# A change to a kernel

A Trainium2 kernel in raw Bass. Each change is traced through the code before it is run; then its result is given, and at the end why.

## The inputs

From the reference program:

~~~python
D_MODEL = 2048
BATCH = 1
SEQ = 256
DEPTH = 1
D_RNN = 2048
RNN_HEADS = 16
RNN_BLOCK = D_RNN // RNN_HEADS
CONV_WIDTH = 4
LRU_C = 8.0
MLA_HEADS = 16
Q_LORA = 512
KV_LORA = 512
QK_NOPE = 128
QK_ROPE = 64
V_HEAD = 128
ROPE_THETA = 10000.0
Q_BLOCK = 128
PEER_HEADS = 8
N_KEYS = 128
N_EXPERTS = N_KEYS * N_KEYS
D_KEY = 256
PEER_TOPK = 16
PEER_CHUNK = 128
DN_ALPHA = (2.0 * DEPTH) ** 0.25
DN_BETA = (8.0 * DEPTH) ** -0.25
LN_EPS = 1e-5
RMS_EPS = 1e-6
IN_WIDTHS = (D_RNN, D_RNN, Q_LORA, KV_LORA, QK_ROPE, D_MODEL, D_MODEL)
IN_COLS = sum(IN_WIDTHS)
IN_SPLITS = tuple(int(v) for v in np.cumsum(IN_WIDTHS)[:-1])
kernel_name = "hybrid_rglru_mla_peer_deepnorm_adaln"
~~~

The reference program's inputs, by name, type and shape:

~~~text
x: float32 [1, 256, 2048]
c: float32 [1, 2048]
positions: int32 [1, 256]
w_ada: float32 [1, 2048, 12288]
b_ada: float32 [1, 12288]
w_in: float32 [1, 2048, 9280]
conv_w: float32 [1, 4, 2048]
conv_b: float32 [1, 2048]
w_rg_a: float32 [1, 16, 128, 128]
b_rg_a: float32 [1, 2048]
w_rg_x: float32 [1, 16, 128, 128]
b_rg_x: float32 [1, 2048]
rg_lambda: float32 [1, 2048]
w_rnn_out: float32 [1, 2048, 2048]
q_norm_g: float32 [1, 512]
w_uq: float32 [1, 512, 3072]
kv_norm_g: float32 [1, 512]
w_ukv: float32 [1, 512, 4096]
w_mla_out: float32 [1, 2048, 2048]
w_o: float32 [1, 2048, 2048]
ln1_g: float32 [1, 2048]
ln1_b: float32 [1, 2048]
peer_wq: float32 [1, 2048, 2048]
peer_keys: float32 [1, 2, 128, 128]
peer_u: float32 [1, 16384, 2048]
peer_v: float32 [1, 16384, 2048]
ln2_g: float32 [1, 2048]
ln2_b: float32 [1, 2048]
~~~

## The kernel

This version passes the check below. Parts that the changes do not touch are left out, as marked.

~~~python
import math
from contextlib import ExitStack
import numpy as np
import concourse.bass as bass
from concourse import mybir
F32 = mybir.dt.float32
F32R = mybir.dt.float32r
U32 = mybir.dt.uint32
I32 = mybir.dt.int32
ALU = mybir.AluOpType
ACT = mybir.ActivationFunctionType
AX_X = mybir.AxisListType.X
P = 128
D = 2048
S = 256
NT = S // P
KT = D // P
# ... lines 18 to 22 left out
PH, NK, TOPK = 8, 128, 16
# ... lines 24 to 27 left out
GELU_C, GELU_S = 0.044715, 2.0 * math.sqrt(2.0 / math.pi)
# ... lines 29 to 33 left out
UNIT = 2048
RING = 4
B_QC, B_KVC, B_XR, B_G, B_G2, B_RNN, B_MLA, B_O, B_WQ, B_END = 0, 1, 2, 10, 12, 18, 22, 26, 30, 34
# ... lines 37 to 39 left out
GROUP = 4
FRONT, ARENA = 20480, 32520
K_ID, K_MASK, K_ROT, K_IOTA, K_INVF, K_ONES, K_END = 0, 128, 512, 640, 656, 657, 785
# ... lines 43 to 66 left out
def layouts(a):
    w_in, w_ada = a["w_in"][0], a["w_ada"][0]
    first = w_ada[:, :2 * D].reshape(2, RING, 2, P, 2, 4, 512).transpose(5, 0, 1, 3, 2, 4, 6)
# ... lines 70 to 74 left out
    out = {
# ... lines 76 to 81 left out
        "w_uqr": uq[:, :, :, NOPE:].transpose(1, 0, 2, 3).reshape(P, LT * HEADS * ROPE),
        "w_uq_h": uq[:, :, :, :NOPE].transpose(2, 1, 0, 3).reshape(HEADS * P, LT * NOPE),
        "w_uk_h": ukv[:, :, :, :NOPE].transpose(2, 1, 0, 3).reshape(HEADS * P, LT * NOPE),
        "w_uv_p": ukv[:, :, :, NOPE:].reshape(LT, P, HEADS // 2, 2 * VH).transpose(2, 1, 0, 3).reshape(HEADS // 2 * P, LT * 2 * VH),
        "w_rg": gates.transpose(1, 0, 3, 2, 4).reshape(4 * 2 * P, 4 * P),
        "keysT": a["peer_keys"][0].transpose(2, 0, 1).reshape(P, 2 * NK),
# ... lines 88 to 95 stand in the diff
    def __init__(self, eng, sem):
        self.eng, self.sem, self.base, self.n = eng, sem, 0, 0
    def do(self, ins):
        ins.then_inc(self.sem, 1)
        self.n += 1
        return ins
    def wait(self):
        self.eng.wait_ge(self.sem, self.base + self.n)
    def enter(self, i, first, per):
        self.kept, self.per = self.base + self.n, per
        self.base, self.n = i * per + (self.kept - first * per), 0
    def leave(self, rounds):
        assert self.n == self.per, (self.n, self.per)
        self.base, self.n = self.kept + rounds * self.per, 0
def build(nc, t, out):
    with ExitStack() as ctx:
        def sem(name):
            return ctx.enter_context(nc.semaphore(name))
        with nc.sbuf_tensor("front", [P, FRONT], F32) as front, nc.sbuf_tensor("arena", [P, ARENA], F32) as arena:
# ... lines 115 to 118 left out
        ps = ctx.enter_context(nc.psum_tensor("ps", [P, 8, 512], F32))
        R_RING, R_MODS, R_PADA = 0, 8192, 16384
        R_HT, R_WORK, R_HG, R_G, R_OT, R_SM = 0, 4096, 14336, 18432, 26624, 30720
        def at(off, n):
            return arena[:, off:off + n]
        def infront(off, n):
            return front[:, off:off + n]
# ... lines 126 to 128 left out
        def small(n):
            sm[0] += n
            assert sm[0] <= ARENA
            return sm[0] - n
        ring = [infront(R_RING + UNIT * s, UNIT) for s in range(RING)]
        ring3 = [r.rearrange("p (t c) -> p t c", t=4) for r in ring]
        mods = [infront(R_MODS + D * i, D) for i in range(4)]
        pada = [infront(R_PADA + D * i, D) for i in range(2)]
# ... lines 137 to 142 left out
        ident = cst[:, K_ID:K_ID + P]
# ... lines 144 to 160 left out
        o_bn = [small(24) for _ in range(NT)]
        bn6 = [at3(o, 4, 6) for o in o_bn]
        mv2, rstd2 = (at3(small(2 * NT), NT, 2) for _ in range(2))
        shift2 = at(small(NT), NT)
        mv, rstd, shift = ([v[:, T, :] for T in range(NT)] for v in (mv2, rstd2, shift2.unsqueeze(2)))
        zraw = at(small(8), 8)
# ... lines 167 to 173 stand in the diff
        qcT, kvT = at3(W, LT, S), at3(W + 1024, LT, S)
        cosT, sinT, krT = (at(W + o, S) for o in (2048, 2304, 2560))
        qkn = [at(W + 2816 + 2 * S * i, 2 * S) for i in range(2)]
        uqr = at3(R_G, LT, HEADS * ROPE)
        o_qr, o_qrs = R_G + 4096, R_G + 6144
        vv = [at3(R_OT + S * h, NT, VH) for h in range(HEADS)]
# ... lines 180 to 207 left out
        h2 = [at(W + 2 * D + D * i, D) for i in range(NT)]
# ... lines 209 to 215 left out
        tops, topi, topf = tk_at(2 * TOPK), tk_at(2 * TOPK).bitcast(U32), tk_at(2 * TOPK)
# ... lines 217 to 226 left out
            return fresh[:, 3072:4096], (split["hg"][:, 3072:4096] if i < 26 else fresh[:, 0:1024])
        def by_tile(part):
            return part.rearrange("p (k s) -> p k s", k=KT)
# ... lines 230 to 236 stand in the diff
        ln1 = [at(R_HG, D), at(R_HG + D, D)]
        ln2 = [at(R_G + 2 * D, D), at(R_OT, D)]
        ln_t = at(R_OT + D, D)
        norm_rows = arena[0:4, R_G + 2 * D:R_G + 3 * D]
        zeros = colA
# ... lines 242 to 248 stand in the diff
        in_ring = [sem(f"in_ring{i}") for i in range(RING)]
        in_head = [sem(f"in_head{i}") for i in range(2)]
        in_wg, in_x2, in_ln1, in_rows, in_keys = (sem(n) for n in ("in_wg", "in_x2", "in_ln1", "in_rows", "in_keys"))
# ... lines 252 to 258 left out
        in_ada = [sem(f"in_ada{i}") for i in range(3)]
        in_ada2 = [sem(f"in_ada2_{i}") for i in range(4)]
# ... lines 261 to 269 stand in the diff
        acc_ok, modc_done, hT_ok = (sem(n) for n in ("acc_ok", "modc_done", "hT_ok"))
        unit_used, out_act, out_dve = (sem(n) for n in ("unit_used", "out_act", "out_dve"))
# ... lines 272 to 278 left out
        mod_done, mod_ok, mix_ok, mix_t, mix_hi = (sem(n) for n in ("mod_done", "mod_ok", "mix_ok", "mix_t", "mix_hi"))
        var_ok, std1_ok, h2T_done, h2T_out = (sem(n) for n in ("var_ok", "std1_ok", "h2T_done", "h2T_out"))
        sc_done, sc_out, stage_ok, best_ok, gexp_ok, topk_ok, zero_ok = (sem(n) for n in (
            "sc_done", "sc_out", "stage_ok", "best_ok", "gexp_ok", "topk_ok", "zero_ok"))
        shift_ok, norm_ok, norm1_ok = sem("shift_ok"), sem("norm_ok"), sem("norm1_ok")
        decay_ok = sem("decay_ok")
# ... lines 285 to 290 stand in the diff
            return ps[:, 2 * (b % 2):2 * (b % 2) + 2, :]
        @block.sync
        def _(sp):
            sp.dma_start(at(o_par, P + 24 + 6 * KT), t["par"]).then_inc(in_par, 16)
            def ada(j, i, first):
                for s in range(RING):
                    if not first:
                        sp.wait_ge(ada_used, i * 8 + (16 * j + 2 * (s - 3)))
                    sp.dma_start(ring[s], t["ada_first"][bass.ds(i * (RING * P) + (8 * j + s) * P, P), :]).then_inc(in_ring[s], 16)
# ... lines 300 to 303 left out
            for j in range(4):
                if j == 0:
                    ada(0, 0, True)
                    sp.dma_start(at(R_HT, KT * S), t["xT"]).then_inc(in_xT, 16)
                with sp.Fori(1 if j == 0 else 0, 2) as i:
                    ada(j, i, False)
                for c, b in enumerate((B_QC, B_KVC, B_XR)):
                    if j >= 2:
                        sp.wait_ge(unit_used, 3 * j - 5 + c)
# ... lines 313 to 318 left out
            def units(w, g, b):
                for s in range(RING):
                    sp.wait_ge(unit_used, b * RING + (s - 3))
                    sp.dma_start(ring[s], t[w][bass.ds(g * (RING * P) + s * P, P), :]).then_inc(in_ring[s], 16)
            sp.dma_start(at(R_G, LT * HEADS * ROPE), t["w_uqr"]).then_inc(in_uqr, 16)
            sp.wait_ge(ada_used, 2 * ADA_UNITS)
            for s in range(RING):
                sp.dma_start(ring[s][:, 0:1024], half_unit(1, s)).then_inc(in_ring[s], 16)
# ... lines 327 to 335 left out
            def unit_load(b, s):
                sp.wait_ge(unit_used, 4 * b + s - 3)
                sp.dma_start(ring[s], input_unit(b, s)).then_inc(in_ring[s], 16)
# ... lines 339 to 368 left out
            sp.dma_start(at3(W, NT, D), t["x"][0].rearrange("(t p) c -> p t c", p=P)).then_inc(in_x2, 16)
# ... lines 370 to 372 left out
            sp.wait_ge(unit_used, 4 * (B_RNN + 4))
            for i, n in enumerate(("ln1_g", "ln1_b")):
                sp.dma_start(ln1[i], bass.AP(t[n].tensor, t[n].offset, [[0, P], [1, D]])).then_inc(in_ln1, 16)
            with sp.Fori(0, 4) as g:
                units("w_o_u", g, g + B_O)
            def query_weights(u, landed):
                sp.dma_start(wslot[u], t["peer_wq_u"][u * P:(u + 1) * P, :]).then_inc(landed, 16)
            sp.wait_ge(slo_ok, 16)
            query_weights(9, in_wq[9])
            for s in range(RING):
                sp.wait_ge(unit_used, 4 * B_WQ + s - 3)
# ... lines 384 to 390 left out
            sp.wait_ge(unit_used, 4 * B_WQ + 5)
            query_weights(15, in_wq[15])
            for s in range(RING):
                sp.wait_ge(unit_used, 4 * B_WQ + s + 6)
# ... lines 395 to 402 left out
            sp.wait_ge(in_out, 64 * NT)
        @block.gpsimd
        def _(pool):
# ... lines 406 to 420 left out
            for e in range(TOPK):
                s = first_u[e]
                if e == 0:
                    pool.wait_ge(topk_ok, 1)
                elif s == 2 and e < 4:
                    pool.wait_ge(dots_done, 2 * GROUP)
                elif s in first_u[:e]:
# ... lines 428 to 504 stand in the diff
                return pe.matmul(o, l, r, start=start, stop=stop, skip_group_check=True, **k)
            pe.wait_ge(in_cst, 16)
            def unit(b, s):
                o = psblock(b).rearrange("p b (h c) -> p (b h) c", h=2)
                pe.wait_ge(in_ring[s], 16 * (b + SLOT_BASE))
                w = ring[s][:, 0:1024].rearrange("p (t c) -> p t c", t=4)
# ... lines 511 to 514 left out
                last.then_inc(unit_used, 1)
# ... lines 516 to 529 left out
            def early_unit(j, c):
# ... lines 531 to 537 left out
                last.then_inc(unit_used, 1)
# ... lines 539 to 553 left out
            mm(ps[:, 4, 0:S], cst[:, K_ROT:K_ROT + P], krraw, True, True).then_inc(krot_done, 1)
# ... lines 555 to 641 left out
            def head_unit(b, s):
# ... lines 643 to 649 left out
                for k in range(4):
# ... lines 651 to 656 left out
                    for T in range(NT if b >= B_G else 0):
                        rows, ot = slice(T * P, (T + 1) * P), psblock(b)[:, T, :]
# ... lines 659 to 689 left out
            def split_blocks(b0, src, evac, ready, first=0, rounds=2, between=None, behind=None):
                hi, lo = by_tile(src[0]), by_tile(src[1])
                with pe.Fori(first, rounds) as g:
                    for k2 in range(2):
# ... lines 694 to 697 left out
                        for s in range(RING):
# ... lines 699 to 702 left out
                            for k in range(4):
                                kt = 4 * s + k
                                start, end = kt == 0, kt == KT - 1
                                for T in range(NT):
                                    rows = slice(T * P, (T + 1) * P)
# ... lines 708 to 713 left out
            def modulation(ch):
                pe.wait_ge(col_ok, 6 if ch == 3 else 5)
                if ch:
                    pe.wait_ge(mod_ok, ch)
                for kt in range(KT):
                    last = mm(ps[:, 4 + kt // 4, kt % 4 * P:(kt % 4 + 1) * P],
                              arena[:, o_mod + (2 + ch) * KT + kt:o_mod + (2 + ch) * KT + kt + 1].to_broadcast([P, P]), ident, True, True)
                last.then_inc(mod_done, 1)
# ... lines 722 to 725 left out
            def branch_blocks(first, rounds, between=None):
                split_blocks(B_G2, S_HT, lambda g, k: pe.wait_ge(out_act, g * 2 + (B_G2 + k - 1)),
                             first=first, rounds=rounds, between=between, ready=lambda s: pe.wait_ge(slo_ok, s + 1))
            def attended_blocks(first, rounds, behind):
                split_blocks(B_MLA, S_OT, lambda g, k: pe.wait_ge(out_dve, g * 2 + (5 + k)),
                             first=first, rounds=rounds, ready=lambda s: pe.wait_ge(slo_ok, 12), behind=behind)
            def output_blocks(first, rounds, behind=None):
                split_blocks(B_O, S_MIX, lambda g, k: pe.wait_ge(out_dve, g * 2 + (9 + k)),
                             first=first, rounds=rounds, ready=lambda s: pe.wait_ge(slo_ok, 12 + s + 1), behind=behind)
# ... lines 735 to 780 left out
            def query_unit(u, half=(0, 1, 2, 3), depth=(0, 1, 2, 3)):
# ... lines 782 to 787 left out
                else:
                    pe.wait_ge(in_ring[s], 16 * (B_WQ + SLOT_BASE))
# ... lines 790 to 802 left out
            def first_half(m, s):
                if m == 0:
                    pe.wait_ge(in_ring[s], 16 * (B_WQ + SLOT_BASE))
# ... lines 806 to 810 left out
            def first_scores(m):
                pe.wait_ge(*((half_ok, 1) if m == 0 else (out_act, B_RNN + 1)))
                mm(ps[:, 2 + m, 0:P], qT[0][:, m, 0:P], keysT[:, m, :], True, True).then_inc(score0_done, 1)
# ... lines 814 to 842 left out
            query_unit(0, (2, 3)).then_inc(unit_used, 1)
            for s in range(1, RING):
                query_unit(s, (2, 3)).then_inc(unit_used, 1)
            for b in range(1, 4):
                pe.wait_ge(*((stage_ok, 2) if b == 1 else (out_act, B_RNN + b)))
                for s in range(RING):
                    query_unit(RING * b + s).then_inc(unit_used, 1)
                    if s == 0:
# ... lines 851 to 872 stand in the diff
                for j in range(4):
                    last = mm(ps[:, j, :], ident[0:4, n:n + 1].to_broadcast([4, P]), norm_rows[:, j * 512:(j + 1) * 512], True, True)
                last.then_inc(rows_ok, 1)
            pe.wait_ge(zero_ok, 1)
            for T in range(NT):
                pe.wait_ge(*((out_act, B_RNN + 5) if T == 0 else (mod_ok, 4)))
# ... lines 879 to 885 stand in the diff
                    for n in range(4):
                        products(PH + n, T)
                        row_broadcast(n)
                with pe.Fori(1 if T == 0 else PH + 4, (T + 1) * PH - 1) as H:
                    products(H, T)
                if T == 0:
                    products(PH - 1, T, end=True)
# ... lines 893 to 900 stand in the diff
            A = act.activation
            act.dma_start(cst, t["cst"]).then_inc(in_cst, 16)
            pos = t["positions"]
            act.dma_start(pt[0].bitcast(I32), bass.AP(pos.tensor, pos.offset, [[0, P], [1, S]])).then_inc(in_pos, 16)
            act.wait_ge(in_par, 16)
            A(sigc, colB[:, 0:16], ACT.Sigmoid).then_inc(sigc_ok, 1)
            act.wait_ge(y_need, 1)
            A(lt[1], lt[0], ACT.Exp, scale=-1.0).then_inc(y_ok, 1)
            act.wait_ge(r_ok, 1)
            A(pt[3], pt[2], ACT.Sin).then_inc(sin_ok, 1)
            A(pt[4], pt[2], ACT.Sin, scale=0.5).then_inc(sin_ok, 1)
            def latent(b, off, bank):
                act.wait_ge(unit_used, 10 + b)
                A(at(off, 1024), ps[:, bank:bank + 2, :].rearrange("p b c -> p (b c)"), ACT.Copy).then_inc(out_act, 1)
# ... lines 915 to 917 left out
            A(krraw, ps[:, 4, 0:S], ACT.Copy).then_inc(kr_out, 1)
            def channels_out(b, off, func=ACT.Copy):
                act.wait_ge(unit_used, 4 * (b + 1))
# ... lines 921 to 924 left out
            for i in range(2):
                act.wait_ge(ssq_done, i + 1)
                A(rs2[i], ps[:, 6 + i, 0:S], ACT.Sqrt, bias=eps_rms, scale=1.0 / RANK).then_inc(std_ok, 1)
            act.wait_ge(hT_ok, KT)
            A(S_HT[0], at(S_HT[2], KT * S), ACT.Copy).then_inc(shi_ok, 1)
            for g in range(4):
                act.wait_ge(q_done, g + 1)
                A(at(o_qr + 512 * g, 512), ps[:, 4 + g, :], ACT.Copy).then_inc(q_out, 1)
            def head_weight(i):
# ... lines 934 to 937 left out
                else:
                    act.wait_ge(unit_used, 4 * b + s - 1 if i > 1 else 4 * B_XR + 5)
# ... lines 940 to 945 left out
                A(wh[1], ring[s][:, 1024:2048], ACT.Copy).then_inc(whi_ok, 1)
            head_weight(0)
            head_weight(1)
            act.wait_ge(unit_used, 4 * (B_XR + 2))
            A(infront(GR + 512, 512), ps[:, 3, :], ACT.Copy).then_inc(out_act, 1)
            def output(h):
                act.wait_ge(h_o, h + 1)
                A(at(R_OT + S * h, S), ps[:, 7, S:2 * S], ACT.Copy).then_inc(h_oout, 1)
            def probabilities(h):
# ... lines 955 to 957 left out
                A(at(W + 4736, 3 * P), ps[:, 6, 0:3 * P], ACT.Copy).then_inc(h_tout, 1)
            def gate_out(g, k):
# ... lines 960 to 963 left out
                act.sem_inc(gates_out, 1)
            def recurrence(g):
# ... lines 966 to 975 left out
                A(at(GT, 1024), at(GT, 1024), ACT.Sigmoid, scale=GELU_S).then_inc(gelu_ok, 1)
                act.wait_ge(tanh_ok, g + 1)
                A(infront(TP, 1024), infront(TP, 1024), ACT.Sqrt).then_inc(sqrt_ok, 1)
                if g == 3:
                    act.wait_ge(unit_used, 4 * B_SPLIT + 26)
# ... lines 981 to 983 left out
            for h in range(HEADS):
# ... lines 985 to 991 left out
                A(qkn[h % 2], ps[:, 4, :], ACT.Copy).then_inc(h_qkout, 1)
                act.wait_ge(h_v, h + 1)
                A(at3(R_OT + S * (h - h % 2), 2, S)[:, :, h % 2 * VH:(h % 2 + 1) * VH], ps[:, 7, 0:2 * VH].rearrange("p (a c) -> p a c", a=2), ACT.Copy).then_inc(h_vout, 1)
# ... lines 995 to 1005 left out
                A(sc[:, P:3 * P], sc[:, P:3 * P], ACT.Exp, bias=snm[:, 1:2], scale=SM_SCALE, accum_out=ssum[:, 1:2]).then_inc(h_exp, 1)
# ... lines 1007 to 1015 left out
            def high(src):
                A(src[0], at(src[2], KT * S), ACT.Copy).then_inc(shi_ok, 1)
            def weight(g, b, s):
                act.wait_ge(in_ring[s], g * 32 + 16 * (b + SLOT_BASE))
                act.wait_ge(unit_used, g * 8 + (4 * b + s - 1))
                A(whi[s % 2], ring[s], ACT.Copy).then_inc(whi_ok, 1)
# ... lines 1022 to 1036 left out
            def branch_gate(g, b):
                k = b % 2
                act.wait_ge(unit_used, g * 8 + 4 * (b + 1))
                if b == B_G2:
                    act.wait_ge(mod_used, 4 * KT)
                A(arena[:, bass.ds(g * 2048 + (R_G + 2048 + 1024 * k), 1024)],
                  ps[:, 2 * k:2 * k + 2, :].rearrange("p b c -> p (b c)"), ACT.Sigmoid).then_inc(out_act, 1)
            act.wait_ge(wlo_ok, 4 * (B_G2 - B_SPLIT) + 2)
# ... lines 1045 to 1051 stand in the diff
            modulation(1)
            def mixed_high(j):
                act.wait_ge(mix_t, j + 1)
                A(split["w1"][:, 1024 * j:1024 * (j + 1)], ps[:, 4 + 2 * (j % 2):6 + 2 * (j % 2), :].rearrange("p b c -> p (b c)"), ACT.Copy).then_inc(mix_hi, 1)
# ... lines 1056 to 1074 left out
            def norm(T, c, n):
                act.wait_ge(shift_ok, n)
                x = x1[T][:, 512 * c:512 * (c + 1)]
                A(x, x, ACT.Identity, bias=shift[T], scale=rstd[T][:, 1:2]).then_inc(norm_ok, 1)
# ... lines 1079 to 1090 left out
            def stage_scores(H, ahead):
                A(stage, arena[:, bass.ds(H * (2 * NK) + (R_OT + ahead * 2 * NK), 2 * NK)], ACT.Copy).then_inc(stage_ok, 1)
            def gate_exp(H, ahead):
                act.wait_ge(best_ok, H + (ahead + 1))
                A(gexp, best, ACT.Exp, bias=negbest, accum_out=gsum).then_inc(gexp_ok, 1)
            def query(b):
                k = b % 2
                act.wait_ge(unit_used, 4 * (B_WQ + b + 1))
                if b >= 2:
                    act.wait_ge(sc_done, b - 1)
                A(at(R_G + KT * S + 1024 * k, 1024), ps[:, 2 * k:2 * k + 2, :].rearrange("p b c -> p (b c)"), ACT.Copy).then_inc(out_act, 1)
            def scores_out(b):
# ... lines 1103 to 1110 stand in the diff
                for i in range(GROUP):
                    last = A(arena[:, bass.ds(H * TOPK + (o_gate + n * GROUP + i), 1)], zs[:, c0 + i:c0 + i + 1], ACT.Copy, scale=zg[:, c0 + i:c0 + i + 1])
                last.then_inc(a_ok, 1)
            def diagonals(H, q):
                act.wait_ge(a_ok, H * (TOPK // GROUP) + (q + 3))
                for i in range(GROUP):
# ... lines 1117 to 1122 stand in the diff
                return A(qT[0][:, m, 0:P], ps[:, m, 0:P], ACT.Copy)
            def first_stage(m):
                act.wait_ge(score0_done, m + 1)
                A(stage[:, m * NK:(m + 1) * NK], ps[:, 2 + m, 0:NK], ACT.Copy).then_inc(stage_ok, 1)
# ... lines 1127 to 1137 left out
            A(qT[0][:, 0:2, P:2 * P], ps[:, 0, :].rearrange("p (m s) -> p m s", m=2)[:, :, P:2 * P], ACT.Copy).then_inc(half_ok, 1)
            gate_exp(0, 0)
            act.sem_inc(a_ok, 2)
            act.wait_ge(unit_used, 4 * (B_WQ + 1))
            A(at(R_G + KT * S + 512, 512), ps[:, 1, :], ACT.Copy).then_inc(out_act, 1)
            scores_out(0)
# ... lines 1144 to 1182 stand in the diff
                A(rstd[T][:, 0:1], mv[T][:, 1:2], ACT.Sqrt, bias=eps_ln).then_inc(std1_ok, 1)
            last = NT * PH - 1
# ... lines 1185 to 1218 stand in the diff
            me = Chain(dve, dve_s)
            V = dve
            TT, TS, STT = V.tensor_tensor, V.tensor_scalar, V.scalar_tensor_tensor
            me.do(V.memset(eps_rms, RMS_EPS))
            me.do(V.memset(eps_ln, LN_EPS))
# ... lines 1224 to 1229 left out
            def softplus():
# ... lines 1231 to 1234 left out
                dve.sem_inc(y_need, 1)
# ... lines 1236 to 1256 left out
            def angles():
# ... lines 1258 to 1267 left out
                c1 = 6.28125
# ... lines 1269 to 1277 left out
                dve.sem_inc(r_ok, 1)
# ... lines 1279 to 1515 left out
            def last_rows(g, i):
                dve.wait_ge(in_ada2[i % 4], g * 32 + (3 * 64 + 16 * (i // 4 + 1)))
                dve.wait_ge(mod_used, g * 8 + (7 * KT + i))
                STT(last_part, ada_raw2[i % 4], cact[:, bass.ds(g * 8 + i, 1)], last_part, ALU.mult, ALU.add).then_inc(mod_used, 1)
# ... lines 1520 to 1569 left out
            def joined_affine(g, i):
                if i == 1:
                    mixed_low(3)
                if i == 2:
                    dve.wait_ge(in_ln1, 32)
                    dve.wait_ge(mod_ok, 3)
# ... lines 1576 to 1599 left out
            def last_stats(T):
# ... lines 1601 to 1605 left out
                V.bn_aggr(mv[T], bn6[T][:, :, :]).then_inc(var_ok, 1)
            def last_scale(T):
# ... lines 1608 to 1610 left out
                TS(shift[T], mv[T][:, 0:1], rstd[T][:, 1:2], -1.0, ALU.mult, ALU.mult).then_inc(shift_ok, 1)
            dve.wait_ge(unit_used, 4 * B_WQ)
# ... lines 1613 to 1615 left out
            dve.sem_inc(out_dve, 1)
# ... lines 1617 to 1621 left out
            for c in range(2):
                dve.wait_ge(h2T_done, c + 1)
                for a in range(4):
                    kt = 4 * c + a
                    last = TS(hT[:, kt, 0:P], ps[:, 4 + c, a * P:(a + 1) * P], g_col[:, kt:kt + 1], b_col[:, kt:kt + 1], ALU.mult, ALU.add)
                last.then_inc(h2T_out, 1)
            for c in range(4):
                xs = x1[1][:, 512 * c:512 * (c + 1)]
# ... lines 1630 to 1636 stand in the diff
            pairs = [(cand.rearrange("p a b -> p (a b)"), best, bestj)]
            def hold():
                me.wait()
                dve.sem_inc(dve_gate, 1)
# ... lines 1641 to 1655 left out
            def top_halves(H):
                if isinstance(H, int) and H == 0:
                    for a in range(2):
                        dve.wait_ge(stage_ok, a + 1)
                        dve.sem_inc(dve_gate, 1)
                        top16(halves[a:a + 1])
                else:
# ... lines 1663 to 1673 stand in the diff
            def experts(H):
                me.wait()
                me.do(TS(ranki[:, 0:TOPK], bestj, 4, None, ALU.logical_shift_right))
                me.do(TS(ranki[:, TOPK:], bestj, 15, None, ALU.bitwise_and))
                me.wait()
                me.do(V.tensor_copy(rankf, ranki))
# ... lines 1680 to 1688 left out
                STT(arena[:, bass.ds(H * TOPK + o_idx, TOPK)].bitcast(U32), keyf[:, 0:TOPK], float(NK), keyf[:, TOPK:], ALU.mult, ALU.add
                    ).then_inc(topk_ok, 1)
# ... lines 1691 to 1703 left out
            dve.wait_ge(h2T1_out, 6)
            V.memset(zeros, 0.0).then_inc(zero_ok, 1)
# ... lines 1706 to 1716 stand in the diff
                TT(u, u, z, ALU.mult).then_inc(z_ok, 1)
            for e in range(TOPK):
                s, q = first_u[e], e // GROUP
                if e % GROUP == 0:
                    dve.wait_ge(a_ok, q + 1)
                dve.wait_ge(in_u[s], 16 * (first_u[:e + 1].count(s)))
                V.tensor_tensor_reduce(uslot[s], uslot[s], h2[0], 1.0, 0.0, ALU.mult, ALU.add, zraw[:, e % 8:e % 8 + 1]).then_inc(dots_done, 1)
                if e % GROUP == GROUP - 1:
# ... lines 1725 to 1741 stand in the diff
                    cs = slice(512 * c, 512 * (c + 1))
                    me.do(STT(x1[T][:, cs], x1[T][:, cs], mv[T][:, 0:1], ln2[0][:, cs], ALU.subtract, ALU.mult))
                    if c == 0:
                        dve.wait_ge(std1_ok, T + 3)
                        me.do(V.reciprocal(rstd[T][:, 1:2], rstd[T][:, 0:1]))
                    me.wait()
                    STT(x1[T][:, cs], x1[T][:, cs], rstd[T][:, 1:2], ln2[1][:, cs], ALU.mult, ALU.add).then_inc(ln2_ok, 1)
            def residual_of(T, cs):
                me.wait()
                me.do(STT(x1[T][:, cs], x1[T][:, cs], ALPHA, h2[T][:, cs], ALU.mult, ALU.add))
                me.wait()
                me.do(V.bn_stats(bn6[T][:, cs.start // 512, :], x1[T][:, cs]))
            def chunk(c):
# ... lines 1755 to 1761 stand in the diff
                    gated_sum(0, c)
                me.wait()
                dve.sem_inc(rows_need, 1)
            def norm_row(n, op):
                dve.wait_ge(rows_ok, n + 1)
                for T in range(NT):
                    me.do(TT(x1[T], x1[T], ps[:, 0:4, :].rearrange("p b c -> p (b c)"), op))
                me.wait()
                dve.sem_inc(rows_need, 1)
            def first_stats():
# ... lines 1772 to 1774 left out
                V.bn_aggr(mv[0], bn6[0][:, :, :]).then_inc(var_ok, 1)
            def first_rows():
                dve.wait_ge(ln2_rows_ok, 2)
                normalized(0)
# ... lines 1779 to 1798 stand in the diff
            me.wait()
            V.bn_aggr(mv[1], bn6[1][:, :, :]).then_inc(var_ok, 1)
            normalized(1)
INPUTS = ("x", "c", "positions", "w_ada", "b_ada", "w_in", "conv_w", "conv_b", "w_rg_a", "b_rg_a", "w_rg_x", "b_rg_x",
          "rg_lambda", "w_rnn_out", "q_norm_g", "w_uq", "kv_norm_g", "w_ukv", "w_mla_out", "w_o", "ln1_g", "ln1_b",
# ... lines 1804 to 1815 left out
~~~

## The check

Each version is built for the chip and then run in the instruction-level simulator with its race detector on. The run must end, and the outputs must be finite and agree with the reference within bounds. A version can fail by a data race, a semaphore race, a deadlock, NaN or inf, wrong values, a read of memory that it has not written, or a refusal by the build. The simulator fills memory that was never written with NaN and refuses most reads of bytes that still belong to an earlier tile.

## Change 1, to the kernel above

~~~diff
--- before.py
+++ after.py
@@ -88,8 +88,9 @@
     }
     for n in ("w_rnn_out", "w_mla_out", "w_o", "peer_wq"):
         out[n + "_u"] = unit_rows(a[n][0], wide)
-    for n in ("ln1_g", "ln1_b", "ln2_g", "ln2_b", "peer_u", "peer_v"):
+    for n in ("ln1_g", "ln1_b", "ln2_g", "ln2_b"):
         out[n] = a[n]
+    out["peer_uv"] = np.concatenate([a["peer_u"][0], a["peer_v"][0]], axis=1).reshape(-1, D)
     return {n: np.ascontiguousarray(v) for n, v in out.items()}
 DOTS_STEPS, TOPK_STEPS = 12, 25
 class Chain:
@@ -167,7 +168,7 @@
         zu = at(small(8), 8)
         zg = at(small(8), 8)
         zs = at(small(8), 8)
-        idxu, idxv = (at(small(8), 8).bitcast(U32) for _ in range(2))
+        idx8 = at(small(8), 8).bitcast(U32)
         o_gate = small(NT * EXPERTS)
         o_idx = small(NT * EXPERTS)
         W = R_WORK
@@ -230,7 +231,7 @@
         whi = [split["pada"][:, UNIT * i:UNIT * (i + 1)] for i in range(2)]
         wlo = [split["ring"][:, UNIT * i:UNIT * (i + 1)] for i in range(RING)]
         reused = [pada[1], mods[0], at(R_G, D), at(R_G + D, D)]
-        wslot = ring + [pada[0]] + reused + [at(R_G + 3 * D, D), mods[3]] + reused + [pada[0]]
+        wslot = ring + [pada[0]] + reused + [at(R_G + 3 * D, D), infront(R_MODS + 3 * D, D)] + reused + [pada[0]]
         wslot3 = [w.rearrange("p (t c) -> p t c", t=4) for w in wslot]
         ln_cols = colA[:, 0:2 * KT]
         g_col, b_col = colA[:, 32:32 + KT], colA[:, 48:48 + KT]
@@ -242,7 +243,10 @@
         zeros4 = zeros.unsqueeze(1).to_broadcast([P, 4, P])
         qT = [at3(R_G + KT * S + 1024 * i, 4, S) for i in range(2)]
         uslot = [at(R_HG, D), at(R_HG + D, D), mods[1], mods[2]] + ring
-        vslot = [at(R_G + 3 * D, D)] + reused + [pada[0], at(R_HT, D), at(R_HT + D, D)]
+        gate2 = at(R_G + 3 * D, D)
+        vslot = [infront(R_MODS + 3 * D, D)] + reused + [pada[0], at(R_HT, D), at(R_HT + D, D)]
+        pair = [at(R_HG, 2 * D), infront(R_RING, 2 * D), infront(R_RING + 2 * D, 2 * D), infront(R_MODS + 2 * D, 2 * D),
+                infront(R_MODS, 2 * D), at(R_G, 2 * D), infront(R_PADA, 2 * D), at(R_HT, 2 * D)]
         first_u = (0, 1, 2, 3, 4, 5, 6, 7, 0, 1, 2, 3, 4, 5, 6, 7)
         diag = [at(W + 8192 + P * i, P) for i in range(8)]
         in_cst, in_par, in_pos, in_xT, in_kr = (sem(n) for n in ("in_cst", "in_par", "in_pos", "in_xT", "in_kr"))
@@ -261,9 +265,10 @@
         mod_used, col_ok = sem("mod_used"), sem("col_ok")
         in_u = [sem(f"in_u{i}") for i in range(8)]
         in_v = [sem(f"in_v{i}") for i in range(8)]
+        in_pair = in_u
         dve_s, act_s, pool_s = sem("dve_self"), sem("act_self"), sem("pool_self")
         rope_ok = sem("rope_ok")
-        pool_gate, dve_gate = sem("pool_gate"), sem("dve_gate")
+        pool_gate, dve_gate, act_gate = sem("pool_gate"), sem("dve_gate"), sem("act_gate")
         ada_used = sem("ada_used")
         sigc_ok, y_need, y_ok = (sem(n) for n in ("sigc_ok", "y_need", "y_ok"))
         r_ok, sin_ok = sem("angles_ok"), sem("sin_ok")
@@ -285,6 +290,10 @@
         whi_ok, wlo_ok, shi_ok, slo_ok = (sem(n) for n in ("whi_ok", "wlo_ok", "shi_ok", "slo_ok"))
         dots_done, z_ok, a_ok, diag_ok, pv_done, y_done = (sem(n) for n in ("dots_done", "z_ok", "a_ok", "diag_ok", "pv_done", "y_done"))
         ln2_ok, in_out = sem("ln2_ok"), sem("in_out")
+        rows = t["peer_uv"]
+        row_pairs = rows.rearrange("(n two) d -> n (two d)", two=2)
+        def pair_landed(H, e):
+            return H * 32 + (16 * (e // 8) + 16)
         ada_v = t["w_ada"][0].rearrange("(t p) c -> p t c", p=P)
         block = ctx.enter_context(nc.Block())
         def psblock(b):
@@ -428,77 +437,53 @@
                     pool.wait_ge(dots_done, 2 * GROUP + first_u.index(s) + 1)
                 elif s >= 4:
                     pool.wait_ge(unit_used, 4 * B_WQ + s - 3)
-                pool.indirect_dma_start(uslot[s], None, t["peer_u"][0], bass.IndirectOffsetOnAxis(arena[:, o_idx + e:o_idx + e + 1].bitcast(U32), 0)
+                pool.indirect_dma_start(uslot[s], None, rows, bass.IndirectOffsetOnAxis(arena[:, o_idx + e:o_idx + e + 1].bitcast(U32), 0)
                                         ).then_inc(in_u[s], 16)
-            def index_group(ix, H, e):
+            def index_at(e):
+                return bass.IndirectOffsetOnAxis(arena[:, o_idx + e:o_idx + e + 1].bitcast(U32), 0)
+            def first_v(e):
+                if e < 8:
+                    pool.wait_ge(unit_used, 4 * B_WQ + (11, 12, 13, 14, 15, 16, 16, 16)[e])
+                else:
+                    pool.wait_ge(pv_done, 2 * GROUP + e - 7)
+                pool.indirect_dma_start(vslot[e % 8], None, rows, index_at(e), element_offset=D).then_inc(in_v[e % 8], 16)
+            def first_pair(s):
+                pool.wait_ge(dots_done, 2 * GROUP + (10, 14, 16, 16, 16, 16, 16, 16)[s])
+                if s >= 3:
+                    pool.wait_ge(pv_done, 2 * GROUP + (9, 11, 13, 14, 16)[s - 3])
+                pool.indirect_dma_start(pair[s], None, row_pairs, index_at(TOPK + s)).then_inc(in_pair[s], 16)
+            def pair_group(H, e):
                 pool.sem_inc(pool_gate, 1)
-                me.do(pool.tensor_copy(ix[:, e % 8:e % 8 + GROUP], arena[:, bass.ds(H * TOPK + (o_idx + e), GROUP)].bitcast(U32)))
+                me.do(pool.tensor_copy(idx8[:, e % 8:e % 8 + GROUP], arena[:, bass.ds(H * TOPK + (o_idx + e), GROUP)].bitcast(U32)))
                 me.wait()
                 pool.sem_inc(pool_gate, 1)
-            def u_group(H, ahead, q):
-                e = ahead * TOPK + q * GROUP
-                if q == 0:
-                    pool.wait_ge(topk_ok, H + (ahead + 1))
-                pool.wait_ge(dots_done, H * TOPK + (e + GROUP))
-                index_group(idxu, H, e)
-                for s in range(e % 8, e % 8 + GROUP):
-                    pool.indirect_dma_start(uslot[s], None, t["peer_u"][0], bass.IndirectOffsetOnAxis(idxu[:, s:s + 1], 0)).then_inc(in_u[s], 16)
-            def v_group(H, q):
-                e = q * GROUP
-                pool.wait_ge(pv_done, H * TOPK + (e + GROUP))
-                index_group(idxv, H, e)
-                for s in range(e % 8, e % 8 + GROUP):
-                    pool.indirect_dma_start(vslot[s], None, t["peer_v"][0], bass.IndirectOffsetOnAxis(idxv[:, s:s + 1], 0)).then_inc(in_v[s], 16)
-            def first_v(s):
-                pool.wait_ge(unit_used, 4 * B_WQ + (10, 12, 13, 14, 15, 16, 16, 16)[s])
-                pool.indirect_dma_start(vslot[s], None, t["peer_v"][0], bass.IndirectOffsetOnAxis(arena[:, o_idx + s:o_idx + s + 1].bitcast(U32), 0)
-                                        ).then_inc(in_v[s], 16)
-            u_group(0, 1, 0)
-            first_v(0)
-            u_group(0, 1, 1)
-            u_group(0, 1, 2)
-            for s in (1, 2, 3):
-                first_v(s)
-            u_group(0, 1, 3)
-            for s in (4, 5, 6, 7):
-                first_v(s)
-            for q in (2, 3):
-                v_group(0, q)
+                for i in range(e, e + GROUP):
+                    s = i % 8
+                    pool.wait_ge(pv_done, H * TOPK + (i + 1))
+                    pool.sem_inc(pool_gate, 1)
+                    pool.indirect_dma_start(pair[s], None, row_pairs, bass.IndirectOffsetOnAxis(idx8[:, s:s + 1], 0)).then_inc(in_pair[s], 16)
+            pool.wait_ge(topk_ok, 2)
+            first_pair(0)
+            for e in (0, 1):
+                first_v(e)
+            first_pair(1)
+            for e in (2, 3):
+                first_v(e)
+            first_pair(2)
+            for e in range(4, TOPK):
+                first_v(e)
+            for s in range(3, 8):
+                first_pair(s)
             last = NT * PH - 1
-            with pool.Fori(1, last - 2) as H:
-                me.enter(H, 1, 2 * TOPK // GROUP)
-                for q in range(TOPK // GROUP):
-                    u_group(H, 1, q)
-                    v_group(H, q)
-            me.leave(last - 3)
-            u_group(last - 1, 0, 0)
-            v_group(last - 2, 0)
-            v_group(last - 2, 1)
-            u_group(last - 1, 0, 1)
-            v_group(last - 2, 2)
-            u_group(last - 1, 0, 2)
-            v_group(last - 2, 3)
-            v_group(last - 1, 0)
-            u_group(last - 1, 0, 3)
-            v_group(last - 1, 1)
-            u_group(last, 0, 0)
-            v_group(last - 1, 2)
-            v_group(last - 1, 3)
-            u_group(last, 0, 1)
-            v_group(last, 0)
-            u_group(last, 0, 2)
-            v_group(last, 1)
-            pool.wait_ge(dots_done, last * TOPK + 3 * GROUP + GROUP)
-            def one(table, e, slots, landed):
-                o, s = o_idx + last * TOPK + e, e % 8
-                pool.indirect_dma_start(slots[s], None, t[table][0], bass.IndirectOffsetOnAxis(arena[:, o:o + 1].bitcast(U32), 0)).then_inc(landed[s], 16)
-            for u, v in ((12, 8), (13, None), (14, 9), (15, 10), (None, 11)):
-                if u is not None:
-                    one("peer_u", u, uslot, in_u)
-                if v is not None:
-                    pool.wait_ge(pv_done, last * TOPK + v + 1)
-                    one("peer_v", v, vslot, in_v)
-            v_group(last, 3)
+            with pool.Fori(1, last) as H:
+                me.enter(H, 1, TOPK // GROUP)
+                for e in range(8, 8 + TOPK, GROUP):
+                    if e == TOPK:
+                        pool.wait_ge(topk_ok, H + 2)
+                    pair_group(H, e)
+                me.leave(last - 1)
+            for e in (8, 12):
+                pair_group(last, e)
         @block.tensor
         def _(pe):
             def mm(o, l, r, start, stop, **k):
@@ -851,22 +836,27 @@
                         scores(b - 1)
             scores(3)
             pe.sem_inc(pv_done, 2 * GROUP)
+            def first_products():
+                for e in range(TOPK):
+                    s = e % 8
+                    pe.wait_ge(in_v[s], 16 * (e // 8 + 1))
+                    pe.wait_ge(diag_ok, e + 1)
+                    for j in range(4):
+                        last = mm(ps[:, j, :], diag[s], vslot[s][:, j * 512:(j + 1) * 512], False, False)
+                    last.then_inc(pv_done, 1)
             def products(H, T, count=TOPK, end=False):
                 for e in range(count):
-                    q = e % (2 * GROUP)
-                    pe.wait_ge(in_v[q], H * 32 + 16 * (e // (2 * GROUP) + 1))
+                    s = e % 8
+                    pe.wait_ge(in_pair[s], pair_landed(H, e))
                     pe.wait_ge(diag_ok, H * TOPK + (e + 1))
                     for j in range(4):
-                        last = mm(ps[:, 4 * T + j, :], diag[q], vslot[q][:, j * 512:(j + 1) * 512], False, end and e == TOPK - 1)
+                        last = mm(ps[:, 4 * T + j, :], diag[s], pair[s][:, D + j * 512:D + (j + 1) * 512], False, end and e == TOPK - 1)
                     last.then_inc(pv_done, 1)
-            def last_products(H, T, count):
+            def last_product(H, T):
                 pe.wait_ge(diag_ok, H * TOPK + TOPK)
-                for e in range(TOPK - count, TOPK):
-                    pe.wait_ge(in_v[e % 8], H * 32 + 32)
+                pe.wait_ge(in_pair[7], pair_landed(H, TOPK - 1))
                 for j in range(4):
-                    for e in range(TOPK - count, TOPK):
-                        last = mm(ps[:, 4 * T + j, :], diag[e % 8], vslot[e % 8][:, j * 512:(j + 1) * 512], False, e == TOPK - 1)
-                    last.then_inc(y_done, 1)
+                    mm(ps[:, 4 * T + j, :], diag[7], pair[7][:, D + j * 512:D + (j + 1) * 512], False, True).then_inc(y_done, 1)
             def row_broadcast(n):
                 pe.wait_ge(in_rows, 64)
                 pe.wait_ge(*((ln2_rows_ok, 1) if n == 3 else (rows_need, n + 1)))
@@ -879,7 +869,7 @@
                 for j in range(4):
                     mm(ps[:, 4 * T + j, :], zeros, zeros4, True, False)
                 if T == 0:
-                    products(0, 0)
+                    first_products()
                     pe.wait_ge(sc_out, 12)
                     modulation(3)
                 else:
@@ -893,8 +883,8 @@
                     pe.wait_ge(pv_done, 2 * GROUP + EXPERTS)
                     pe.sem_inc(y_done, 4)
                 else:
-                    products(NT * PH - 1, T, count=TOPK - 2)
-                    last_products(NT * PH - 1, T, 2)
+                    products(NT * PH - 1, T, count=TOPK - 1)
+                    last_product(NT * PH - 1, T)
         @block.scalar
         def _(act):
             me = Chain(act, act_s)
@@ -1045,7 +1035,7 @@
             weights(B_G2, branch_gate, rounds=3)
             def modulation(ch):
                 act.wait_ge(mod_done, ch + 1)
-                A(mods[ch], ps[:, 4:8, :].rearrange("p b c -> p (b c)"), ACT.Copy).then_inc(mod_ok, 1)
+                A(gate2 if ch == 3 else mods[ch], ps[:, 4:8, :].rearrange("p b c -> p (b c)"), ACT.Copy).then_inc(mod_ok, 1)
             high(S_OT)
             modulation(0)
             weights(B_RNN)
@@ -1103,8 +1093,8 @@
                 act.wait_ge(sc_done, b + 1)
                 for T in range(NT):
                     A(at(R_OT + D * T + 512 * b, 512), ps[:, 4 + 2 * (b % 2) + T, :], ACT.Copy).then_inc(sc_out, 1)
-            def weigh(H, ahead, q):
-                n, c0, c1 = ahead * (TOPK // GROUP) + q, q % 2 * GROUP, (q % 2 + 1) * GROUP
+            def weigh(H, q):
+                n, c0, c1 = q, q % 2 * GROUP, (q % 2 + 1) * GROUP
                 act.wait_ge(z_ok, H * (TOPK // GROUP) + (n + 1))
                 me.do(A(zs[:, c0:c1], zu[:, c0:c1], ACT.Sigmoid, scale=GELU_S))
                 me.wait()
@@ -1117,6 +1107,18 @@
                     e = q * GROUP + i
                     act.wait_ge(pv_done, H * TOPK + (e + 1))
                     A(diag[e % 8], ident, ACT.Copy, scale=arena[:, bass.ds(H * TOPK + (o_gate + e), 1)]).then_inc(diag_ok, 1)
+            def last_rows(n, e0, e1):
+                H, o = NT * PH - 1, o_gate + (NT * PH - 1) * TOPK
+                act.wait_ge(z_ok, H * (TOPK // GROUP) + 4 + n)
+                me.do(A(zs[:, e0 % 8:e1 % 8 + 1], zu[:, e0 % 8:e1 % 8 + 1], ACT.Sigmoid, scale=GELU_S))
+                me.wait()
+                for e in range(e0, e1 + 1):
+                    last = A(at(o + e, 1), zs[:, e % 8:e % 8 + 1], ACT.Copy, scale=zg[:, e % 8:e % 8 + 1])
+                last.then_inc(a_ok, 1)
+                act.wait_ge(a_ok, H * (TOPK // GROUP) + 6 + n)
+                for e in range(e0, e1 + 1):
+                    act.wait_ge(pv_done, H * TOPK + (e + 1))
+                    A(diag[e % 8], ident, ACT.Copy, scale=at(o + e, 1)).then_inc(diag_ok, 1)
             act.sem_inc(sc_out, 4)
             def half_out(m):
                 act.wait_ge(half_done, m + 1)
@@ -1144,39 +1146,37 @@
             act.wait_ge(sc_out, 6)
             act.wait_ge(topk_ok, 1)
             stage_scores(0, 1)
-            weigh(0, 0, 0)
-            weigh(0, 0, 1)
+            weigh(0, 0)
+            weigh(0, 1)
             gate_exp(0, 1)
             query(1)
             scores_out(1)
             act.wait_ge(sc_out, 8)
             act.wait_ge(topk_ok, 2)
             stage_scores(0, 2)
-            weigh(0, 0, 2)
-            weigh(0, 0, 3)
+            weigh(0, 2)
+            weigh(0, 3)
             query(2)
             scores_out(2)
-            weigh(0, 1, 0)
-            gate_exp(0, 2)
             query(3)
             scores_out(3)
             act.wait_ge(sc_out, 12)
-            diagonals(0, 0)
-            for q in range(1, TOPK // GROUP):
-                weigh(0, 1, q)
+            for q in range(TOPK // GROUP):
                 diagonals(0, q)
-            modulation(3)
+            def head(H, staged=True, first=0):
+                for q in range(first, TOPK // GROUP):
+                    weigh(H, q)
+                    diagonals(H, q)
+                    if q == 0:
+                        gate_exp(H, 1)
+                    if q == 1 and staged:
+                        act.wait_ge(topk_ok, H + 2)
+                        act.sem_inc(act_gate, 1)
+                        stage_scores(H, 2)
             def loop(first, end):
                 with act.Fori(first, end) as H:
                     me.enter(H, first, TOPK // GROUP)
-                    for q in range(TOPK // GROUP):
-                        if q == 0:
-                            act.wait_ge(topk_ok, H + 2)
-                            stage_scores(H, 2)
-                        if q == 1:
-                            gate_exp(H, 2)
-                        weigh(H, 1, q)
-                        diagonals(H, q)
+                    head(H)
                 me.leave(end - first)
             def ln2_std(T):
                 act.wait_ge(var_ok, T + 3)
@@ -1185,34 +1185,27 @@
             def ln2_row(n, dst):
                 act.wait_ge(rows_ok, n + 1)
                 A(dst, ps[:, 0:4, :].rearrange("p b c -> p (b c)"), ACT.Copy).then_inc(ln2_rows_ok, 1)
-            loop(1, PH + 4)
+            weigh(1, 0)
+            diagonals(1, 0)
+            modulation(3)
+            gate_exp(1, 1)
+            weigh(1, 1)
+            diagonals(1, 1)
+            act.wait_ge(topk_ok, 3)
+            stage_scores(1, 2)
+            head(1, first=2)
+            loop(2, PH + 4)
             ln2_row(2, ln2[1])
-            loop(PH + 4, last - 2)
+            loop(PH + 4, last - 1)
             ln2_row(3, ln2[0])
             ln2_std(0)
-            act.wait_ge(topk_ok, last)
-            stage_scores(last, 0)
-            diagonals(last - 2, 0)
-            diagonals(last - 2, 1)
-            weigh(last - 1, 0, 0)
-            gate_exp(last, 0)
-            weigh(last - 1, 0, 1)
-            diagonals(last - 2, 2)
-            weigh(last - 1, 0, 2)
-            diagonals(last - 2, 3)
-            diagonals(last - 1, 0)
-            weigh(last - 1, 0, 3)
-            diagonals(last - 1, 1)
-            weigh(last, 0, 0)
-            diagonals(last - 1, 2)
-            diagonals(last - 1, 3)
-            weigh(last, 0, 1)
-            diagonals(last, 0)
-            diagonals(last, 1)
-            weigh(last, 0, 2)
-            diagonals(last, 2)
-            weigh(last, 0, 3)
-            diagonals(last, 3)
+            head(last - 1, staged=False)
+            for q in range(3):
+                weigh(last, q)
+                diagonals(last, q)
+            last_rows(0, 12, 13)
+            last_rows(1, 14, 14)
+            last_rows(2, 15, 15)
             ln2_std(1)
         @block.vector
         def _(dve):
@@ -1630,7 +1623,7 @@
                 TS(xs, xs, rstd[1][:, 1:2], shift[1], ALU.mult, ALU.add).then_inc(norm1_ok, 1)
             def topk(H):
                 top_halves(H)
-                top_pairs()
+                top_pairs(H)
                 experts(H)
                 expert_gates(H)
             halves = [(stage[:, a * NK:(a + 1) * NK], tops[:, a * TOPK:(a + 1) * TOPK], topi[:, a * TOPK:(a + 1) * TOPK]) for a in range(2)]
@@ -1663,11 +1656,14 @@
                     dve.wait_ge(stage_ok, H + 2)
                     dve.sem_inc(dve_gate, 1)
                     top16(halves)
-            def top_pairs():
+            def top_pairs(H):
                 me.do(TT(cand, tops[:, 0:TOPK].unsqueeze(2).to_broadcast([P, TOPK, TOPK]),
                          tops[:, TOPK:].unsqueeze(1).to_broadcast([P, TOPK, TOPK]), ALU.add))
                 me.wait()
-                me.do(V.tensor_copy(topf, topi))
+                if isinstance(H, int) and H == 0:
+                    me.do(TS(topf, topi, 2.0, None, ALU.mult))
+                else:
+                    me.do(V.tensor_copy(topf, topi))
                 hold()
                 top16(pairs)
                 TS(negbest, best[:, 0:1], -1.0, None, ALU.mult).then_inc(best_ok, 1)
@@ -1706,11 +1702,13 @@
             me.wait()
             dve.sem_inc(dots_done, 2 * GROUP)
             def gelu_of(H, q):
-                c0, c1 = q % 2 * GROUP, (q % 2 + 1) * GROUP
-                dve.wait_ge(dots_done, H * TOPK + (q * GROUP + 3 * GROUP))
+                gelu_rows(H, q * GROUP, q * GROUP + GROUP)
+            def gelu_rows(H, e0, e1):
+                c0, c1 = e0 % 8, e0 % 8 + e1 - e0
+                dve.wait_ge(dots_done, H * TOPK + (2 * GROUP + e1))
                 z, u = zraw[:, c0:c1], zu[:, c0:c1]
                 me.do(TT(u, z, z, ALU.mult))
-                me.do(TT(zg[:, c0:c1], z, arena[:, bass.ds(H * TOPK + (o_gate + q * GROUP), GROUP)], ALU.mult))
+                me.do(TT(zg[:, c0:c1], z, arena[:, bass.ds(H * TOPK + (o_gate + e0), e1 - e0)], ALU.mult))
                 me.wait()
                 me.do(TS(u, u, GELU_C, 1.0, ALU.mult, ALU.add))
                 me.wait()
@@ -1725,17 +1723,30 @@
                     gelu_of(0, q)
                 if e == 2 * GROUP - 1:
                     topk(1)
-            def dots(H, T, topk_too):
+            def dot(H, T, e):
+                s = e % 8
+                dve.wait_ge(in_pair[s], pair_landed(H, e))
+                u = pair[s][:, 0:D]
+                V.tensor_tensor_reduce(u, u, h2[T], 1.0, 0.0, ALU.mult, ALU.add, zraw[:, s:s + 1]).then_inc(dots_done, 1)
+            def dots(H, T):
                 for q in range(TOPK // GROUP):
-                    b = q % 2
-                    c0, c1 = b * GROUP, (b + 1) * GROUP
                     dve.wait_ge(a_ok, H * (TOPK // GROUP) + (q + 1))
-                    for s in range(c0, c1):
-                        dve.wait_ge(in_u[s], H * 32 + 16 * (q // 2 + 1))
-                        V.tensor_tensor_reduce(uslot[s], uslot[s], h2[T], 1.0, 0.0, ALU.mult, ALU.add, zraw[:, s:s + 1]).then_inc(dots_done, 1)
+                    for e in range(q * GROUP, (q + 1) * GROUP):
+                        dot(H, T, e)
                     gelu_of(H, q)
-                    if q == 0 and topk_too:
+                    if q == 0:
                         topk(H + 1)
+            def last_dots(H, T):
+                for q in range(3):
+                    dve.wait_ge(a_ok, H * (TOPK // GROUP) + (q + 1))
+                    for e in range(q * GROUP, (q + 1) * GROUP):
+                        dot(H, T, e)
+                    gelu_of(H, q)
+                dve.wait_ge(a_ok, H * (TOPK // GROUP) + 4)
+                for e0, e1 in ((12, 14), (14, 15), (15, 16)):
+                    for e in range(e0, e1):
+                        dot(H, T, e)
+                    gelu_rows(H, e0, e1)
             def normalized(T):
                 dve.wait_ge(var_ok, T + 3)
                 for c in range(4):
@@ -1755,7 +1766,7 @@
                 return slice(512 * c, 512 * (c + 1))
             def gated_sum(T, c):
                 dve.wait_ge(y_done, 4 * T + c + 1)
-                me.do(TT(h2[T][:, chunk(c)], ps[:, 4 * T + c, :], mods[3][:, chunk(c)], ALU.mult))
+                me.do(TT(h2[T][:, chunk(c)], ps[:, 4 * T + c, :], gate2[:, chunk(c)], ALU.mult))
             def sums_read():
                 dve.wait_ge(mod_ok, 4)
                 for c in range(4):
@@ -1779,20 +1790,19 @@
             def loop(first, end, T):
                 with dve.Fori(first, end) as H:
                     me.enter(H, first, DOTS_STEPS + TOPK_STEPS)
-                    dots(H, T, True)
+                    dots(H, T)
                 me.leave(end - first)
             loop(1, PH, 0)
-            dots(PH, 1, True)
-            dots(PH + 1, 1, True)
+            dots(PH, 1)
             sums_read()
-            dots(PH + 2, 1, True)
+            dots(PH + 1, 1)
             norm_row(0, ALU.mult)
-            dots(PH + 3, 1, True)
+            dots(PH + 2, 1)
             norm_row(1, ALU.add)
             first_stats()
-            loop(PH + 4, NT * PH - 1, 1)
+            loop(PH + 3, NT * PH - 1, 1)
             first_rows()
-            dots(NT * PH - 1, 1, False)
+            last_dots(NT * PH - 1, 1)
             for c in range(4):
                 gated_sum(1, c)
                 residual_of(1, chunk(c))
~~~

### Trace

1. The hunks, in order.
- Layouts: `peer_u` and `peer_v` are joined into `peer_uv`, reshaped to (32768, D).
- `idxu`/`idxv` become one `idx8`.
- `wslot`/`vslot` name `infront(R_MODS + 3 * D, D)`; new `gate2` and `pair[0..7]`.
- `in_pair = in_u`; new semaphore `act_gate`; new `rows`, `row_pairs`, `pair_landed`.
- Pool: the queue is rewritten as `first_v`, `first_pair`, `pair_group`.
- PE: `first_products`, `products` on `pair`, `last_product`.
- Act: `modulation(3)` goes to `gate2`; `head`, `last_rows` and a new order.
- DVE: `topf` doubled for H = 0; `dot`, `dots`, `last_dots`; the loop starts at PH+3.

2. Indices. Row 2i of `peer_uv` is u_i and row 2i+1 is v_i. For H = 0 `TS(topf, topi, 2.0, ...)` doubles both key parts, so the stored index is 2(128a+b), at most 32766 and exact in fp32. The u load takes that row, and `element_offset=D` moves to v. For later H, `row_pairs` takes the plain index and fetches 2D elements, u then v. `topk(1)` passes an int other than 0 and takes the copy branch; a loop register fails `isinstance`. Both branches are one `me.do`, so TOPK_STEPS holds.

3. Overlap of `pair` with the earlier slots. pair0 = uslot 0,1. pair1 = uslot 4,5. pair2 = uslot 6,7. pair3 = uslot 3 + vslot 0. pair4 = vslot 2 + uslot 2. pair5 = vslot 3,4. pair6 = vslot 5,1. pair7 = vslot 6,7. Last uses are u rows 8..15 and v rows 8..15. `first_pair` waits for 8 + 10, 14, 16... dots: pair0 needs rows 8,9 (10), pair1 rows 12,13 (14), pair2 rows 14,15 (16). The pv waits 9, 11, 13, 14, 16 cover v rows 8; 10; 11,12; 9,13; 14,15. All match.

4. `first_v` and the weight slots. vslot0 is wslot[10], free at unit 11. pada1 is unit 11 (12), mods0 unit 12 (13), R_G 13 (14), R_G+D 14 (15), pada0 15 (16), hT 16. The tuple agrees. `gate2` at R_G+6144..8192 is wslot[9], read by unit 9; act writes it after `mod_done` 4, which PE issues after its query units. qT ends at R_G+6144, and ln2[0] ends there too. The reader waits for `mod_ok` 4.

5. Semaphore counts. Each in_u[s] gets two loads in H = 0, giving 32. `pair_landed(1, s)` is 48, then 64. Slot s's uslot load has been consumed by a dot before its pair load is issued, so no two loads share one semaphore in flight. In `pair_group(H, e)` the wait is pv_done >= 16H+i+1; with the seed 8, that is product i-8 of H. For H=1, i=8: 25 = 8+16+1, product (1,0). For i=16: 33, product (1,8). That product follows its diag, a_ok, z_ok and dot, so the u half is consumed too. The last trips, H=14 with e=16..23 and then (15,8),(15,12), reach row 15 of H=15.

6. Does rewriting `idx8` overtake a gather that still reads it? `tensor_copy` for (1,16) rewrites columns 0..3, which the gathers for (1,8..11) take. Before it Pool has waited for pv 32, product (1,7), and topk_ok 3. Neither shows that gathers 8..11 have landed; the removed `u_group` did wait for those dots. What reads the indices, though, is descriptor generation: the Trainium skill says a SWDGE DMA's descriptors are computed on the Q7 cores, and the gathers precede the copy on that Pool queue. Its GPSIMD page also warns that cores do not hold each other between Pool instructions, so a copy by another core is not strictly barred. Between them lie a further index copy with `me.wait()` and its completion, which needs all eight cores to finish that later copy, hence their share of earlier gathers on the queue. That orders index reads done in the gather instruction itself. It stays a risk only if the index read is charged to the transfer.

7. Act order, start. `weigh(0,0..3)` all precede `diagonals(0,0..3)`, which wait a_ok 3..6 against 2+4. diag 8 waits pv 9, product 0, whose diag exists. `weigh(1,0)` needs dots(1,0..3); pair3 needs pv 8+9 and follows first_v(15), pv 16. These depend on H = 0 only. `modulation(3)` needs PE past `first_products`, whose 16 diags are already issued. `gate_exp(1,1)` waits best_ok 3, topk(2), staged by `stage_scores(0,2)` (stage_ok 4). No cycle.

8. Middle trip. DVE dots(H) q0 leads to topk(H+1); act q0 gives gate_exp(H,1), best_ok H+2; q1 waits topk_ok H+2, which DVE posts without needing a_ok beyond q0. Then staging for H+2. `a_ok` waits 4H+q+1 against seed 2 require weigh q-2. Each head holds four `me.do`, equal to `per`.

9. The row broadcasts. row_broadcast(0) follows products(PH) and needs rows_need 1 from `sums_read` after dots(PH). dots(PH) needs products(PH,0..7) only. dots(PH+1) rows 8..15 need products(PH+1,0..7), after row 0; then norm_row(0), row 1, and so on. Row 3 needs ln2_rows_ok 1 after head(PH+3), whose diags need products(PH+3,0..7), which precede row 3. The order closes. `first_rows` waits for ln2_rows_ok 2, given before head(14).

10. Tail. `last_dots` posts z_ok for q0..2 and then for rows 12-13, 14, 15: values 60+4+n, as `last_rows` waits. a_ok reaches 66+n. Before row 12, a_ok 64 means weigh(15,1) has read columns 4..7. `gelu_rows` cuts c0=4..6, 6..7, 7..8. PE runs 15 products, then row 15 on each of the four banks with one y_done each; seeded 4, `gated_sum(1,c)` waits 5..8.

11. Legality and space. GpSimd touches only SBUF. pair7 ends at 4096, pair6 at 20480 = FRONT. `small` shrinks by 8. The declaration of `t` and the builder's `element_offset` stand in unprinted lines.

12. Weighing: slots, counts and order all match on the printed lines. The riskiest access is the early rewrite of `idx8` (step 6), closed by queue order and the intervening `me.wait()` if indices are read at descriptor generation. A data race is the alternative. The forecast is a pass.

Verdict before the run: it passes the check (chance of passing: 66 in 100).

### Result

The version failed with a data race.

~~~text
RaceCondition: Single-core race (core 0)
WRITE(arena) without proper synchronization with prior op READ(arena) that updates in_u0 to 64, but this WRITE only waited on in_u0 >= 48.
Prior Instruction I-1148 :  PL DMACopy out=[dt.float32@arena_set+14336:[[32520, 128], [1, 4096]]] in=[dt.float32@in_peer_uv_set:[[4096, 16384], [1, 4096]], dt.uint32@arena_set+31909:[[32520, 128], [1, 1]], R[Pool_last_index_1146]] queue=qPoolDynamic mode=Copy oob_is_err=True cce_op=AluOpType.bypass single_packet=False ant_dge_precooked=False  update:S[in_u0]+=16
Current Instruction I-1214 :  PL TensorCopy out=[dt.uint32@arena_set+31909:[[32520, 128], [1, 4]]] in=[dt.uint32@arena_set:R[Pool_tmp_1219][[32520, 128], [1, 4]]]  update:S[pool_self]++1
~~~

## Trying a fix

Step 6 found it: I-1214 is `pair_group(1, 16)`'s copy into `idx8`; I-1148 is gather (1,8), raising in_u0 from 48 to 64. The transfer itself reads indices, so queue order fails. Restoring `u_group`'s `dots_done` wait inside `pair_group` covers every copy, columns 4..7 included.

~~~diff
--- before.py
+++ after.py
@@ -454,4 +454,5 @@
                 pool.indirect_dma_start(pair[s], None, row_pairs, index_at(TOPK + s)).then_inc(in_pair[s], 16)
             def pair_group(H, e):
+                pool.wait_ge(dots_done, H * TOPK + (e + GROUP))
                 pool.sem_inc(pool_gate, 1)
                 me.do(pool.tensor_copy(idx8[:, e % 8:e % 8 + GROUP], arena[:, bass.ds(H * TOPK + (o_idx + e), GROUP)].bitcast(U32)))
~~~

With the seed of 8, the wait counts the dots of rows e-8..e-5, each behind its `in_pair` wait, so the old readers of the four columns have landed. For (1,16) that is 36. The following wait for product e-8 already needs those dots through `weigh`, so no new cycle arises. Pool's `me.do` count stays four per trip. The main risk is a second fault later in the reordered loops or tail. Chance of passing: 80 in 100.

The patched version passed the check.

The pass confirms that a `dots_done` wait ahead of each index copy closes the race; no second fault showed. The gathers gain no new order, since the next `pv_done` wait implies those dots. Only the copy's head start over them is given up. "The transfer itself reads indices" says too much: the message shows the checker charging the index read to the DMACopy until completion. The patched version was not run on a chip.

## Why change 1 failed

The rule comes from the message: a gather's read of its index column stays open until its completion is proved. Before the change both `u_group` and `v_group` waited first, on `dots_done` or `pv_done`, and only then called `index_group`.

For a chip the case is unclear. The Trainium skill's DMA page says that Q7 cores compute the descriptors, and a later copy was awaited. Whether the index bytes have been read for good by then is left open here.

The trace in hindsight. Step 6 had the evidence: "Neither shows that gathers 8..11 have landed; the removed `u_group` did wait for those dots". It then assumed that the index read ends at descriptor generation, so that queue order and the later `me.wait()` would close it. The Trainium skill's DMA page gives the completion semaphore as the ordering that a kernel author has.

The size of the gap could be read from the removed line `pool.wait_ge(dots_done, H * TOPK + (e + GROUP))`. At H = 1, e = 16 it asked for 36: the seed 8 plus the dots through row (1,11). In `pair_group` the copy stood before the per-gather waits. The patched version puts the same line back before the copy.

Step 12 named a data race as the alternative, but repeated the closure and forecast a pass.

To carry over. Wherever a copy rewrites index columns, and above all when a wait moves from before it to after it, check that every indirect DMA still reading the overwritten index columns has its completion proved at the copy; order on the Pool queue does not satisfy the checker.
